# A change to a kernel

A Trainium2 kernel in raw Bass. Each change is traced through the code before it is run; then its result is given, and at the end why.

## The inputs

From the reference program:

~~~python
D_MODEL = 1024
BATCH = 1
SEQ = 512
DEPTH = 1
NSA_HEADS = 8
NSA_KV_GROUPS = 2
NSA_GROUP = NSA_HEADS // NSA_KV_GROUPS
NSA_HEAD_DIM = 64
ROPE_DIM = NSA_HEAD_DIM // 4
ROPE_THETA = 500000.0
CMP_BLOCK = 32
CMP_STRIDE = 16
CMP_HIDDEN = 256
SLC_BLOCK = 64
SLC_TOPK = 16
WINDOW = 512
Q_BLOCK = 128
RET_HEADS = 4
RET_QK_DIM = 128
RET_V_DIM = 256
RET_CHUNK = 128
RET_ROPE_THETA = 10000.0
D_FF = 2816
CONV_WIDTH = 3
EPS = 1e-6
NEG = -1e30
NSA_Q_W = NSA_HEADS * NSA_HEAD_DIM
NSA_KV_W = NSA_KV_GROUPS * NSA_HEAD_DIM
RET_QK_W = RET_HEADS * RET_QK_DIM
RET_V_W = RET_HEADS * RET_V_DIM
IN_SPLITS = (NSA_Q_W, 6 * NSA_KV_W, 3 * NSA_HEADS, RET_QK_W, RET_QK_W, RET_V_W, RET_V_W, 2 * D_MODEL)
IN_PROJ_W = sum(IN_SPLITS)
DEPTH_2 = 2
CHUNK = 64
PLE_DIM = 256
MIX_WIDTH = D_MODEL // 2
POOL_WINDOWS = (2, 4, 8, 16)
POOL_GROUPS = len(POOL_WINDOWS)
POOL_GROUP_DIM = MIX_WIDTH // POOL_GROUPS
ATTN_HEADS = 4
ATTN_HEAD_DIM = MIX_WIDTH // (2 * ATTN_HEADS)
N_BRANCHES = 3
def setup_inputs(seed=0):
    out = dict(first_inputs(seed))
    for name, value in second_inputs(seed + 1).items():
        if name != "x":
            out[name + "_2"] = value
    return out
def setup_inputs(seed=0):
    import zlib
    import numpy as np
    out = dict(_drawn_inputs(seed))
    spreads = {}
    factors = {'cmp_pe_k': 200.0,
     'cmp_pe_v': 8.0,
     'ret_gn_w': 6.121,
     'norm_ffn_w': 2.694,
     'ffn_conv_b': 4.808,
     'lam_k1_2': 5.075,
     'norm_ple_g_2': 3.775}
    for name, (base, spread) in spreads.items():
        noise = np.random.default_rng([zlib.crc32(name.encode()), seed]).standard_normal(out[name].shape)
        drawn = base * np.exp(spread * noise) if base else spread * noise
        out[name] = jnp.asarray(drawn.astype(out[name].dtype))
    for name, factor in factors.items():
        out[name] = (out[name] * factor).astype(out[name].dtype)
    return out
~~~

## The kernel

This version passes the check below. Parts that the changes do not touch are left out, as marked.

~~~python
from contextlib import ExitStack, contextmanager
import numpy as np
import concourse.bass as bass
from concourse import mybir
F32 = mybir.dt.float32
F32R = mybir.dt.float32r
ALU = mybir.AluOpType
ACT = mybir.ActivationFunctionType
AX = mybir.AxisListType
P = 128
S = 512
QT = S // P
D = 1024
KD = D // P
NEG = -1e30
EPS = 1e-6
UNIT = 8 * P
BLOCK = 2 * UNIT
LO_PARTS = 4
HEADS, KVG, DH = 8, 2, 64
CMP_BLOCK, CMP_STRIDE, CMP_HIDDEN = 32, 16, 256
NCMP = (S - CMP_BLOCK) // CMP_STRIDE + 1
ROPE_DIM, ROPE_THETA = DH // 4, 500000.0
RH, RDK, RDV, RET_THETA = 4, 128, 256, 10000.0
DFF = 2816
FT = DFF // P
LAYERS = 2
PH = 4
# ... lines 29 to 43 stand in the diff
U_FFN = U_MIX + MIX_UNITS
U_L = U_FFN + sum(2 * c + 8 for c in FFN_CHUNKS)
L_QK, L_MIX, L_MERGE = 4, 12, 28
# ... lines 47 to 52 left out
C1_MIX, C1_FFN, C1_FIN, C1_GN = 0, 8, 16, 24
# ... lines 54 to 62 left out
PAR_N = max(C1_N, C2_N)
K_ID, K_ONE, K_BD, K_CAUSAL, K_CHUNK = 0, 128, 256, 384, 512
# ... lines 65 to 68 left out
SWAP_NSA = [i + 8 if i < 8 else i - 8 if i < 16 else i for i in range(32)]
# ... lines 70 to 75 left out
    def now(self):
        return self.base + self.k
    def due(self, n=1):
        self.k += n
        return self.now()
    def up(self, n=1):
        self.k += n
        return n
# ... lines 84 to 94 left out
def build(nc, stream, xT, tab, decay, rope, par1, par2, pT, out):
    ctx = ExitStack()
    with ctx:
        def sb(name, shape, dt=F32):
            return ctx.enter_context(nc.sbuf_tensor(name, shape, dt))
        def sem(name):
            return ctx.enter_context(nc.semaphore(name))
        bank = [ctx.enter_context(nc.psum_tensor(f"bank{i}", [P, S], F32)) for i in range(2)]
        both = ctx.enter_context(nc.psum_tensor("both", [P, 2 * S], F32))
        bank += [both[:, 0:S], both[:, S:2 * S]]
        bank += [ctx.enter_context(nc.psum_tensor(f"bank{i}", [P, S], F32)) for i in range(4, 8)]
        scores = both[:, :].rearrange("p (e s) -> p e s", e=2)
        b_s0, b_s1, b_cmp, b_o, b_r0, b_r1 = bank[2:8]
        raw = sb("raw", [P, 2, BLOCK])
        w_hi = sb("w_hi", [P, 2, BLOCK], F32R)
        w_lo = sb("w_lo", [P, 2, BLOCK], F32R)
        a_hi = sb("a_hi", [P, KD, S], F32R)
        a_lo = sb("a_lo", [P, KD, S], F32R)
# ... lines 113 to 116 left out
        par = sb("par", [P, PAR_N])
        cst = sb("cst", [P, K_N])
        rstd = sb("rstd", [P, S])
        ssum = sb("ssum", [P, S])
# ... lines 121 to 123 left out
        tile_c = sb("tile_c", [P, S])[:, :]
        prob = sb("prob", [P, 2, S])
        pt = sb("pt", [P, 2, S])
        small = sb("small", [P, 64])
# ... lines 128 to 130 left out
        ones = cst[:, K_ONE:K_ONE + P]
        ones2 = cst[:, K_BD:K_BD + P]
        tile_a, tile_b, tile_d = ta[:, 16:], tb[:, 16:], td[:, 16:]
        eps = small[:, 60:61]
        decay_t = h[:, 0:4, :]
        rope_cn, rope_sn, rope_cr, rope_sr = (h[:, 4 + i, :] for i in range(4))
        def w1(at, n):
            return work[:, at:at + n]
        k_sw = [w1(g * S, S) for g in range(KVG)]
# ... lines 140 to 145 left out
        vc = w1(at + 32, P)
        gn = w1(at + 160, QT * 24).rearrange("p (i c) -> p i c", c=24)
# ... lines 148 to 150 left out
        hid = w1(at + 256, 128).rearrange("p (k c) -> p k c", c=64)
        hidden_rows = (tile_c, tile_b)
# ... lines 153 to 160 left out
        xc = rp[:, 0:992].rearrange("p (m g c) -> p m g c", g=2, c=NCMP)
# ... lines 162 to 166 left out
        hi_done = sem("unit_hi_done")
        lo_done = sem("unit_lo_done")
        unit_done = sem("unit_done")
        evac = sem("unit_evacuated")
# ... lines 171 to 176 stand in the diff
        gains_landed = sem("gains_landed")
        h_tile_ready = sem("h_tile_ready")
        operand_read = sem("operand_read")
        hi_tile_ready = sem("hi_tile_ready")
        x_square_ready = sem("x_square_ready")
# ... lines 182 to 186 left out
        a_tile_ready = sem("a_tile_ready")
        y_tile_ready = sem("y_tile_ready")
        squares_ready = sem("squares_ready")
        square_sum_done = sem("square_sum_done")
        root_ready = sem("root_ready")
        activated = sem("activated")
        to_activate = sem("to_activate")
        to_transpose = sem("to_transpose")
        transposed = sem("transposed")
        gelu_ready = sem("gelu_ready")
# ... lines 197 to 200 left out
        lower_half_copied = sem("lower_half_copied")
        value_rows_copied = sem("value_rows_copied")
        outputs_copied = sem("outputs_copied")
        query_turned = sem("query_turned")
        hidden_ready = sem("hidden_ready")
        compressed = sem("compressed")
        scores_ready = sem("scores_ready")
        max_ready = sem("max_ready")
        exp_ready = sem("exp_ready")
        probs_ready = sem("probs_ready")
        probs_transposed = sem("probs_transposed")
        probs_copied = sem("probs_copied")
# ... lines 213 to 218 left out
        vector_step = sem("vector_step")
# ... lines 220 to 223 left out
        def conv_unit_slot(j):
            return (j // 2) % 2, slice((j % 2) * UNIT, (j % 2 + 1) * UNIT)
        @block.sync
        def _(sp):
            sp.dma_start(par[:, 0:C1_FFN], par1[:, 0:C1_FFN]).then_inc(first_gain_landed, 16)
            for k in range(KD):
# ... lines 230 to 235 stand in the diff
                    sp.dma_start(raw[:, s], stream[g * 2 + s]).then_inc(landed[s], 16)
            for s in range(2):
                sp.wait_ge(lo_done, (GROUPS * 4 - 2 + 2 * s) * LO_PARTS)
                sp.dma_start(raw[:, s], stream[s]).then_inc(landed[s], 16)
            for s in range(2):
                sp.wait_ge(landed[s], 16 * (GROUPS + 1))
            for n in range(KD):
                sp.wait_ge(h_tile_ready, KD * (LAYERS - 1) + n + 1)
                sp.dma_start(out[:, n, :], h[:, n, :]).then_inc(out_stored, 16)
            sp.wait_ge(out_stored, 16 * KD)
        @block.gpsimd
        def _(pool):
            def lo_part(u, j):
                s, cols = conv_unit_slot(j)
                pool.wait_ge(hi_done, u + 1)
                for q in range(LO_PARTS):
# ... lines 252 to 267 stand in the diff
            def scale_output(t):
                pool.wait_ge(output_gated, 4 * t + 4)
                pool.wait_ge(root_inverted, t + 1)
                for e, cols in quarters():
                    pool.tensor_tensor(rg[:, e, cols], rg[:, e, cols], ssum[:, cols], ALU.mult)\
# ... lines 273 to 288 left out
        def _(act):
            def hi_part(u0, j):
                g4 = u0 + (j // 4) * 4
                j %= 4
                s, cols = conv_unit_slot(j)
                if j % 2 == 0:
                    act.wait_ge(landed[s], g4 * 4 + 16)
                act.wait_ge(unit_done, g4 + (j + 1))
                act.activation(w_hi[:, s, cols], raw[:, s, cols], ACT.Copy).then_inc(hi_done, 1)
            def ahead(u0, j):
                hi_part(u0, j + 3)
            pre, res = Count(), Count()
            tables = Count(1)
            sump, root = Count(), Count()
            mx, ex = Count(), Count()
            gelu = Count()
            ptp, ptr, pv = Count(), Count(), Count()
            def load_table(func):
                act.wait_ge(table_loaded, tables.now())
                act.activation(small[:, 54:55], small[:, 55:56], func)\
                    .then_inc(table_loaded, tables.up())
            def tile_root(dst, src, scale, load=True, floor=eps):
                if load:
                    load_table(ACT.Sqrt)
                act.wait_ge(square_sum_done, sump.due())
                act.activation(dst, src, ACT.Sqrt, bias=floor, scale=scale)\
                    .then_inc(root_ready, root.up())
            def square(k, scale=1.0):
                act.activation(m[:, k, :], h[:, k, :], ACT.Square, scale=scale).then_inc(x_square_ready, 1)
            def operand_hi(k, gain):
                act.activation(a_hi[:, k, :], h[:, k, :], ACT.Copy, scale=gain).then_inc(hi_tile_ready, 1)
            act.dma_start(raw[:, 0, 0:UNIT], stream[0, :, 0:UNIT]).then_inc(first_unit_landed, 16)
# ... lines 321 to 365 stand in the diff
                    ins = act.activation(dst, src, ACT.Exp, bias=small[:, b:b + 1], scale=last_scale,
                                         accum_out=small[:, b + 4:b + 5])
                ins.then_inc(exp_ready, ex.up())
            def copy_transposed(parts):
                act.wait_ge(values_added, pv.due())
                act.wait_ge(probs_transposed, ptp.due())
                for dst, src in parts:
                    ins = act.activation(dst, src, ACT.Copy)
                ins.then_inc(probs_copied, ptr.up())
            def lower_half():
                act.wait_ge(values_added, pv.now() + 1)
                act.activation(tile_a[0:DH, :], b_o[DH:P, :], ACT.Copy).then_inc(lower_half_copied, 1)
# ... lines 378 to 382 left out
            def value_rows(e, src):
                act.wait_ge(product_ready, rps.now())
                act.activation(rv[:, :, e * P:(e + 1) * P], src[:, :].rearrange("p (a f) -> p a f", f=P),
                               ACT.Copy).then_inc(value_rows_copied, 1)
# ... lines 387 to 541 left out
        def _(pe):
            pe.sem_inc(unit_done, 4)
            pe.sem_inc(values_added, 1)
            a_rdy, y_rdy = Count(), Count()
            sums, sump = Count(), Count()
            tin, tout = Count(), Count()
            cx, cp = Count(), Count()
# ... lines 549 to 551 left out
            def product(dst, w, rhs_hi, rhs_lo, nk, first=None, start=True, stop=True, ks=None, read=None):
                s, c0 = w
                for k in (range(nk) if ks is None else ks):
                    if first is not None:
                        first(k)
                    cols = slice(c0 + k * P, c0 + (k + 1) * P)
# ... lines 558 to 564 left out
            def unit(u0, j, lag, dsts, rhs, nk, first=None, start=True, stop=True, read=None):
                s, cols = conv_unit_slot(j)
                pe.wait_ge(lo_done, u0 * LO_PARTS + (j + 1) * LO_PARTS)
                pe.wait_ge(evac, u0 + (j + 5 - lag))
                hi, lo = rhs
                for o, dst in enumerate(dsts):
                    ins = product(dst, (s, cols.start + o * nk * P), hi, lo, nk,
                                  first if o == 0 else None, start, stop, read=read)
                ins.then_inc(unit_done, 1)
            def a_op(n=S):
                return (lambda k: a_hi[:, k, :]), (lambda k: a_lo[:, k, :])
            def y_op(at=0):
                return (lambda k: y_hi[:, at + k, :]), (lambda k: y_lo[:, at + k, :])
            def next_a(k):
                pe.wait_ge(a_tile_ready, a_rdy.due())
            def next_y(k):
                pe.wait_ge(y_tile_ready, y_rdy.due())
            def square_sum(dst=None, w=None, src=None):
                pe.wait_ge(squares_ready, sums.due())
                pe.matmul((b_r1 if dst is None else dst)[:, :], ones if w is None else w,
                                  ssum[:, :] if src is None else src, start=True, stop=True)\
                                      .then_inc(square_sum_done, sump.up())
            def transposes(dst, src, n=QT):
# ... lines 588 to 590 left out
                ins.then_inc(transposed, tout.up())
            pe.wait_ge(ones_landed, 16)
            def simple(u0, j, banks=2, first=None, nk=8):
                unit(u0, j, banks, [bank[j % banks][:, :]], a_op(), nk, first)
            def bank4(j):
                return bank[(j + 2) % 4][:, :]
            def result_transposes(u0, j, dst, src):
                pe.wait_ge(evac, u0 + (j + 5))
# ... lines 599 to 629 stand in the diff
                    pe.matmul(dst, x_hi, w_hi[:, s, w], start=q == 0 and k == 0, stop=False)
                    pe.matmul(dst, x_lo, w_hi[:, s, w], start=False, stop=False)
                    ins = pe.matmul(dst, x_hi, w_lo[:, s, w], start=False, stop=q == 3 and k == 3)
                ins.then_inc(unit_done, 1)
# ... lines 634 to 640 stand in the diff
            def compress(kv):
                pe.wait_ge(hidden_ready, kv + 1)
                w2 = par[:, C1_W2 + kv * 128:C1_W2 + (kv + 1) * 128].rearrange("p (k d) -> p k d", d=DH)
                for g in range(KVG):
                    for k in range(2):
                        hc = hid[:, k, g * NCMP:(g + 1) * NCMP]
                        if kv == 0:
                            ins = pe.matmul(b_r0[g * DH:(g + 1) * DH, 0:NCMP], w2[:, k, :], hc,
                                            start=k == 0, stop=k == 1)
                        else:
# ... lines 651 to 667 stand in the diff
                pe.wait_ge(query_turned, KVG * (t + 1))
                def ret_scores(a, dst):
                    pe.matmul(dst[:, 0:S - a * P], rk[:, a * P:(a + 1) * P], rq[:, a * P:S],
                                     start=True, stop=True).then_inc(product_ready, rps.up())
                def ret_transposes(dst, src):
# ... lines 673 to 684 left out
                def attention_scores(j):
                    g, i = j // QT, j % QT
                    n = (i + 1) * P
                    rows = slice(g * DH, (g + 1) * DH)
                    cols = slice(i * P, (i + 1) * P)
# ... lines 690 to 695 left out
                def attention_transposes(j):
                    pe.wait_ge(probs_ready, prb.due())
                    for a in range(j % QT + 1):
                        pe.transpose(b_s0[:, a * P:(a + 1) * P], prob[:, 0, a * P:(a + 1) * P], ident)
                        pe.transpose(b_s1[:, a * P:(a + 1) * P], prob[:, 1, a * P:(a + 1) * P], ident)
                    pe.transpose(b_cmp[0:NCMP, 0:P], pc[:, 0:NCMP], ident)\
                        .then_inc(probs_transposed, ptp.up())
                def attention_values(j):
                    g, i = j // QT, j % QT
                    if i == 0:
                        pe.wait_ge(attention_out_read, ofree.due())
                    col = slice(i * P, (i + 1) * P)
                    pe.matmul(b_o[0:DH, col], vc[:, g * DH:(g + 1) * DH], ptc, start=True, stop=False,
                              skip_group_check=True)
                    for a in range(i + 1):
                        for half in range(2):
                            rows = slice(half * DH, (half + 1) * DH)
                            ins = pe.matmul(b_o[rows, col], v_sw[g][:, a, rows], pt[:, half, a * P:(a + 1) * P],
                                            start=half == 1 and a == 0, stop=a == i, skip_group_check=True)
                    ins.then_inc(values_added, pv.up())
                def retention_products(j):
# ... lines 717 to 730 left out
                    if j == 5:
                        pe.wait_ge(product_read, rfree.due())
                        pe.wait_ge(value_rows_copied, 2 * t + 2)
                        ret_values(0, b_r0)
                        ret_values(1, b_r1)
                    if j == 6:
                        pe.wait_ge(outputs_copied, 2 * t + 2)
                        pe.wait_ge(retention_input_ready, rin.due())
# ... lines 739 to 744 stand in the diff
                        attention_transposes(j)
                attention_scores(0)
                for j in range(RET_UNITS):
                    unit(u0, j, 2, [bank[j % 2][:, :]], a_op(), 8, lambda k, j=j: beside(j, k))
                    if j == 7:
                        square_sum()
# ... lines 751 to 758 left out
            def together(u0, ways, late, rhs, nk, first, lags=()):
                hi, lo = rhs
                for part in (range(nk - late), range(nk - late, nk)):
                    for j in range(ways):
                        s, cols = conv_unit_slot(j)
                        if part[0] == 0:
                            pe.wait_ge(lo_done, u0 * LO_PARTS + (j + 1) * LO_PARTS)
                            pe.wait_ge(evac, u0 + (j + 5 - (lags[j] if j < len(lags) else 4)))
                        ins = product(bank4(j), (s, cols.start), hi, lo, nk, first if j == 0 else None,
                                      ks=part)
                        if part[0] > 0:
                            ins.then_inc(unit_done, 1)
# ... lines 771 to 778 left out
            pairs(U_YA, YA_UNITS, y_op(8), 4, lambda k: pe.wait_ge(attention_out_rounded, KVG * (k + 1)))
# ... lines 780 to 785 left out
            singles(U_MIX, MIX_UNITS, ((lambda k: y_hi[:, merged[k], :]), (lambda k: y_lo[:, merged[k], :])),
                    first=next_y, ways=2, late=4)
# ... lines 788 to 892 left out
        def _(dve):
# ... lines 894 to 906 left out
            def bank4(j):
                return bank[(j + 2) % 4][:, :]
            def leave(u0, j, ins):
                ins.then_inc(evac, 1)
                V.wait_ge(evac, u0 + (j + 5))
            def arrive(u0, j):
                V.wait_ge(vector_step, steps.now())
                V.wait_ge(unit_done, u0 + (j + 5))
            def scaled(dst, src, u0, j):
                arrive(u0, j)
                leave(u0, j, V.tensor_tensor(dst, src, rstd[:, :], ALU.mult))
# ... lines 918 to 926 left out
            def operand_tile(k, g_col):
                g = par[:, g_col + k:g_col + k + 1]
                V.tensor_scalar(a_hi[:, k, :], h[:, k, :], g, None, ALU.mult)\
                    .then_inc(vector_step, steps.up())
                V.wait_ge(vector_step, steps.now())
                V.scalar_tensor_tensor(out=a_lo[:, k, :], in0=h[:, k, :], scalar=g,
                                                in1=a_hi[:, k, :], op0=ALU.mult, op1=ALU.subtract)\
                                                    .then_inc(a_tile_ready, a_rdy.up())
                V.wait_ge(a_tile_ready, a_rdy.now())
            def square_tile(k, last, tmp=tile_a):
# ... lines 937 to 939 left out
                if k:
                    ins = V.tensor_tensor(ssum[:, :], ssum[:, :], tmp, ALU.add)
                    if last:
                        ins.then_inc(squares_ready, sums.up())
                        V.wait_ge(squares_ready, sums.now())
# ... lines 945 to 947 left out
            def rms():
                V.wait_ge(root_ready, root.due())
                V.reciprocal(rstd[:, :], rstd[:, :]).then_inc(vector_step, steps.up())
                V.wait_ge(vector_step, steps.now())
            def rope_in(src, u0, j, swap):
                scaled(tile_a, src, u0, j)
                V.sem_inc(wait_placed, 1)
                V.stream_shuffle(tile_b, tile_a, swap).then_inc(vector_step, steps.up())
            def rope_out(dst, cos, sin):
                V.wait_ge(vector_step, steps.now())
                V.tensor_tensor(tile_b, tile_b, sin, ALU.mult).then_inc(vector_step, steps.up())
                V.tensor_tensor(tile_a, tile_a, cos, ALU.mult).then_inc(vector_step, steps.up())
                V.wait_ge(vector_step, steps.now())
                return V.tensor_tensor(dst, tile_a, tile_b, ALU.add)
            V.memset(small[:, :], 0.0).then_inc(vector_step, steps.up())
# ... lines 963 to 965 left out
            V.memset(vc, 0.0).then_inc(vector_step, steps.up())
            V.memset(ptc, 0.0).then_inc(vector_step, steps.up())
            V.wait_ge(vector_step, steps.now())
# ... lines 969 to 994 stand in the diff
                    .then_inc(vector_step, steps.up())
                V.wait_ge(vector_step, steps.now())
                V.tensor_copy(xc_hi[kv], xc).then_inc(vector_step, steps.up())
                V.wait_ge(vector_step, steps.now())
                V.tensor_tensor(xc_lo[kv], xc, xc_hi[kv], ALU.subtract)\
                    .then_inc(y_tile_ready, y_rdy.up())
                V.wait_ge(y_tile_ready, y_rdy.now())
            def values(j):
# ... lines 1003 to 1044 stand in the diff
                V.wait_ge(scores_ready, score.due())
                diag = scores[:, :, i * P:n]
                V.tensor_tensor(diag, diag, mask.unsqueeze(1).to_broadcast([P, 2, P]), ALU.add)\
                    .then_inc(vector_step, steps.up())
                if cmp:
                    V.tensor_tensor(b_cmp[:, 0:NCMP], b_cmp[:, 0:NCMP],
                                    cst[:, K_CMPA + i * NCMP:K_CMPA + (i + 1) * NCMP], ALU.add)\
# ... lines 1052 to 1095 left out
            def unit_in(t, j):
                u0 = t * RET_UNITS + U_RET
                src = bank[j % 2][:, :]
# ... lines 1099 to 1117 left out
            def attention_out(t, g):
                rows = slice(g * DH, (g + 1) * DH)
# ... lines 1120 to 1131 left out
            def inverse_root(t, quarter):
                if quarter == 0:
                    V.wait_ge(root_ready, root.due())
                cols = slice(quarter * P, (quarter + 1) * P)
# ... lines 1136 to 1143 left out
            def output_lo(t):
                V.wait_ge(output_rounded, 2 * t + 2)
                for e in range(2):
                    V.scalar_tensor_tensor(out=y_lo[:, 2 * t + e, :], in0=rg[:, e, :],
                                           scalar=small[:, 24 + e:25 + e], in1=y_hi[:, 2 * t + e, :],
                                           op0=ALU.mult, op1=ALU.subtract).then_inc(y_tile_ready, y_rdy.up())
                V.wait_ge(y_tile_ready, y_rdy.now())
            def outputs_in(t):
                V.wait_ge(outputs_copied, 2 * t + 2)
                rps.due(2)
                V.tensor_tensor(tile_c, rq, rk, ALU.add).then_inc(retention_input_ready, rin.up())
                V.wait_ge(retention_input_ready, rin.now())
            def slot(t, j):
                last = t - 1 if t > 0 else None
                step_maxima(j)
                if j == 7 and t < RH - 1:
                    next_query(t + 1)
                if j > 0 and j != 6:
# ... lines 1162 to 1168 stand in the diff
                    attention_out(t, 0)
                if last is not None and j == 1:
                    V.wait_ge(output_gated, 4 * last + 4)
                if j == 1:
                    rope_out(rq, rope_cr, rope_sr).then_inc(vector_step, steps.up())
                if j == 2:
                    rope_out(rk, rope_cr, rope_sr).then_inc(retention_input_ready, rin.up())
# ... lines 1176 to 1192 left out
                if j == 7:
# ... lines 1194 to 1201 left out
                    V.tensor_tensor(tile_a, rq, rq, ALU.mult).then_inc(vector_step, steps.up())
                    V.tensor_tensor(ssum[:, :], rk, rk, ALU.mult).then_inc(vector_step, steps.up())
# ... lines 1204 to 1617 left out
def _tables():
# ... lines 1619 to 1624 left out
    half = ROPE_DIM // 2
# ... lines 1626 to 1657 left out
def _unit(w, tiles):
    out = np.zeros((P, 8, P), np.float32)
    for at, (k, n) in enumerate(tiles):
        part = w[k * P:(k + 1) * P, n * P:(n + 1) * P]
        out[:, at, :part.shape[1]] = part
    return out.reshape(P, UNIT)
def _full(w, n, k0=0, nk=8):
    return _unit(w, [(k0 + k, n) for k in range(nk)])
def _cols(w, tiles):
    return np.asarray(w).reshape(tiles, P).T
def _stream(x):
    units = []
    w = x["w_in"][0]
    at = np.cumsum([0, 512, 768, 24, 512, 512, 1024, 1024, 2048])
    q_nsa, kv, g_nsa, q_ret, k_ret, v_ret, g_ret, g_m = (w[:, a:b] for a, b in zip(at[:-1], at[1:]))
    heads = q_nsa.reshape(D, HEADS, DH)
    q_nsa = np.concatenate([heads[:, [t, HEADS // 2 + t]].reshape(D, P) for t in range(4)], axis=1)
    perm = np.concatenate([np.r_[16 * j:16 * j + 16, 64 + 16 * j:80 + 16 * j] for j in range(4)])
    perm = np.concatenate([hd * RDK + perm for hd in range(RH)])
# ... lines 1677 to 1686 stand in the diff
    def two(w, j, nk):
        return _unit(w, [(k, 2 * j + o) for o in range(2) for k in range(nk)])
    rows = x["w_nsa_branch"][0].reshape(HEADS, DH, D)
    w_nsa = np.concatenate([rows[[t, HEADS // 2 + t]].reshape(P, D) for t in range(4)])
    units += [two(w_nsa, j, 4) for j in range(4)]
# ... lines 1692 to 1694 left out
    up, down, t0 = x["w_ffn_up"][0], x["w_ffn_down"][0], 0
# ... lines 1696 to 1722 left out
    both = np.stack(units).reshape(UNITS // 2, 2, P, UNIT)
# ... lines 1724 to 1734 left out
    for kv, (pe, w2) in enumerate((("cmp_pe_k", "cmp_w2_k"), ("cmp_pe_v", "cmp_w2_v"))):
# ... lines 1736 to 1774 left out
~~~

## The check

Each version is built for the chip and then run in the instruction-level simulator with its race detector on. The run must end, and the outputs must be finite and agree with the reference within bounds. A version can fail by a data race, a semaphore race, a deadlock, NaN or inf, wrong values, a read of memory that it has not written, or a refusal by the build. The simulator fills memory that was never written with NaN and refuses most reads of bytes that still belong to an earlier tile.

## Change 1, to the kernel above

~~~diff
--- before.py
+++ after.py
@@ -29,15 +29,16 @@
 POOL_WINDOWS = (2, 4, 8, 16)
 DFF2 = 4096
 PLE = 256
-NSA_UNITS = 12
-CMP_UNITS = 8
+NSA_UNITS = 20
 RET_UNITS = 8
 YA_UNITS = 4
 YB_UNITS = 16
 MIX_UNITS = 8
 FFN_CHUNKS = (8, 8, 6)
-U_CMP = NSA_UNITS
-U_RET = U_CMP + CMP_UNITS
+NSA_BANK = {u: n for n, u in enumerate((0, 1, 2, 3, 4, 6, 8, 10, 12, 14, 16))}
+U_GATES, U_QUERY = 10, (8, 12, 14, 16)
+U_HIDDEN = (5, 7, 9, 11), (13, 15, 17, 18)
+U_RET = NSA_UNITS
 U_YA = U_RET + RH * RET_UNITS
 U_YB = U_YA + YA_UNITS
 U_MIX = U_YB + YB_UNITS
@@ -171,6 +172,10 @@
         x_tile_landed = [sem(f"x_tile_landed_{k}") for k in range(KD)]
         x_landed = sem("x_landed")
         ones_landed = sem("ones_landed")
+        first_lo_done = sem("first_lo_done")
+        first_hi_ready = sem("first_hi_ready")
+        compress_input_copied = sem("compress_input_copied")
+        hidden_copied = sem("hidden_copied")
         first_gain_landed = sem("first_gain_landed")
         constants_landed = sem("constants_landed")
         tables_landed = sem("tables_landed")
@@ -230,6 +235,7 @@
                 sp.dma_start(h[:, k, :], xT[:, k, :]).then_inc(x_tile_landed[k], 16)
             sp.dma_start(raw[:, 0, UNIT:], stream[0, :, UNIT:]).then_inc(landed[0], 16)
             sp.dma_start(raw[:, 1], stream[1]).then_inc(landed[1], 16)
+            sp.wait_ge(first_lo_done, 1)
             with sp.Fori(1, GROUPS) as g:
                 for s in range(2):
                     sp.wait_ge(lo_done, g * (4 * LO_PARTS) + (2 * s - 2) * LO_PARTS)
@@ -252,16 +258,18 @@
                     part = slice(cols.start + q * UNIT // LO_PARTS, cols.start + (q + 1) * UNIT // LO_PARTS)
                     pool.tensor_tensor(w_lo[:, s, part], raw[:, s, part], w_hi[:, s, part],
                                        ALU.subtract).then_inc(lo_done, 1)
-            with pool.Fori(0, U_RET // 4) as g:
-                for j in range(4):
-                    lo_part(g * 4 + j, j)
+            pool.sem_inc(lo_done, LO_PARTS)
+            for u in range(1, U_RET - 1):
+                lo_part(u, u % 4)
+            pool.wait_ge(hi_done, U_RET)
+            pool.sem_inc(lo_done, LO_PARTS)
             for j in range(3):
                 lo_part(U_RET + j, j)
             def quarters():
                 return [(e, slice(c * S // 2, (c + 1) * S // 2)) for e in range(2) for c in range(2)]
             def gate_output(t):
                 pool.wait_ge(activated, t + 2)
-                pool.wait_ge(squares_ready, t + 1)
+                pool.wait_ge(squares_ready, t + 2)
                 for e, cols in quarters():
                     pool.tensor_tensor(rg[:, e, cols], rg[:, e, cols], (rq, rk)[e][:, cols], ALU.mult)\
                         .then_inc(output_gated, 1)
@@ -321,45 +329,67 @@
             act.dma_start(cst[:, K_ONE:K_BD], tab[:, K_ONE:K_BD]).then_inc(ones_landed, 16)
             act.wait_ge(first_unit_landed, 16)
             act.activation(w_hi[:, 0, 0:UNIT], raw[:, 0, 0:UNIT], ACT.Copy).then_inc(hi_done, 1)
+            act.wait_ge(first_gain_landed, 16)
             for k in range(KD):
                 act.wait_ge(x_tile_landed[k], 16)
-                square(k)
+                act.activation(a_hi[:, k, :], h[:, k, :], ACT.Copy, scale=par[:, C1_MIX + k:C1_MIX + k + 1])\
+                    .then_inc(first_hi_ready, 1)
             act.wait_ge(landed[0], 16)
             hi_part(0, 1)
+            for k in range(KD):
+                if k == KD // 2:
+                    hi_part(0, 2)
+                square(k)
             act.dma_start(par[:, C1_FFN:C1_N], par1[:, C1_FFN:C1_N]).then_inc(parameters_landed, 16)
             act.dma_start(cst[:, 0:K_ONE], tab[:, 0:K_ONE]).then_inc(constants_landed, 16)
             act.dma_start(cst[:, K_BD:], tab[:, K_BD:]).then_inc(constants_landed, 16)
             for i in range(LAYERS):
                 act.dma_start(mix_gain[:, i * KD:(i + 1) * KD], par2[i, :, C2_MIX:C2_MIX + KD])\
                     .then_inc(gains_landed, 16)
-            hi_part(0, 2)
+            ahead(0, 0)
             act.wait_ge(to_activate, pre.due())
             act.sem_inc(table_loaded, 1)
+            load_table(ACT.Sqrt)
             act.wait_ge(x_used, 1)
             act.dma_start(h[:, 0:4, :], decay).then_inc(tables_landed, 16)
             act.dma_start(h[:, 4:8, :], rope).then_inc(tables_landed, 16)
-            tile_root(rstd[:, :], b_r1[:, :], 1.0 / D)
+            tile_root(rstd[:, :], b_r1[:, :], 1.0 / D, load=False)
             def run(u0, n):
                 for j in range(n):
                     ahead(u0, j)
-            run(0, NSA_UNITS)
-            act.wait_ge(to_activate, pre.due())
-            act.activation(gn, gn, ACT.Sigmoid).then_inc(activated, res.up())
-            for j in range(CMP_UNITS):
-                if j in (4, 7):
-                    load_table(ACT.Gelu_apprx_tanh)
-                    kv = j // 6
-                    act.wait_ge(evac, U_CMP + kv * 4 + 8)
-                    act.activation(hidden_rows[kv][0:KVG * NCMP, 0:CMP_HIDDEN],
-                                   hidden_rows[kv][0:KVG * NCMP, 0:CMP_HIDDEN], ACT.Gelu_apprx_tanh)\
-                        .then_inc(gelu_ready, gelu.up())
-                ahead(U_CMP, j)
-            load_table(ACT.Exp)
+            def compress_input(kv):
+                act.wait_ge(evac, kv + 5)
+                if kv:
+                    act.wait_ge(y_tile_ready, 1)
+                t16 = (tile_c, tile_d)[kv].rearrange("p (c r) -> p c r", r=CMP_STRIDE)
+                for g in range(KVG):
+                    for par_ in range(2):
+                        for half in range(2):
+                            src = t16[g * DH:(g + 1) * DH, half:half + NCMP, par_::2]
+                            act.activation(xc[par_ * DH:(par_ + 1) * DH, 8 * half:8 * half + 8, g, :],
+                                           src.rearrange("p c r -> p r c"), ACT.Copy)\
+                                .then_inc(compress_input_copied, 1)
+            def hidden_gelu(kv):
+                load_table(ACT.Gelu_apprx_tanh)
+                act.wait_ge(hidden_copied, kv + 1)
+                rows = hidden_rows[kv][0:KVG * NCMP, 0:CMP_HIDDEN]
+                act.activation(rows, rows, ACT.Gelu_apprx_tanh).then_inc(gelu_ready, gelu.up())
             def turn_query(t):
                 for g in range(KVG):
                     act.activation(q_turned[g * DH:(g + 1) * DH, :], m[(1 - g) * DH:(2 - g) * DH, t + 3, :],
                                    ACT.Copy).then_inc(query_turned, 1)
-            turn_query(0)
+            for j in range(1, NSA_UNITS):
+                ahead(0, j)
+                if j in (1, 3):
+                    compress_input(j // 2)
+                if j == 12:
+                    hidden_gelu(0)
+                if j == 14:
+                    act.wait_ge(to_activate, pre.due())
+                    act.activation(gn, gn, ACT.Sigmoid).then_inc(activated, res.up())
+                    turn_query(0)
+            hidden_gelu(1)
+            load_table(ACT.Exp)
             def softmax_step(parts, last_scale):
                 act.wait_ge(max_ready, mx.due())
                 for n, (dst, src, b) in enumerate(parts):
@@ -599,31 +629,35 @@
                 for i in range(QT):
                     ins = pe.transpose(dst[:, i * P:(i + 1) * P], src[:, i * P:(i + 1) * P], ident)
                 ins.then_inc(transposed, tout.up())
-            def x_tile(k):
-                if k > 0:
-                    pe.wait_ge(x_square_ready, k)
-                    pe.matmul(b_r1[:, :], ones, m[:, k - 1, :], start=k == 1, stop=False,
-                              skip_group_check=True)
-                next_a(k)
-            for j in range(NSA_UNITS):
-                unit(0, j, 4, [bank4(j)], a_op(), 8 if j < 11 else 1, x_tile if j == 0 else None)
+            def first_unit(j, first=None, between=None):
+                s, cols = conv_unit_slot(j)
+                pe.wait_ge(hi_done, j + 1)
+                pe.wait_ge(evac, j + 1)
+                for k in range(KD):
+                    if first is not None:
+                        first(k)
+                    w = w_hi[:, s, cols.start + k * P:cols.start + (k + 1) * P]
+                    pe.matmul(bank4(j), w, a_hi[:, k, :], start=k == 0, stop=False)
+                    pe.matmul(bank4(j), w, a_lo[:, k, :], start=False, stop=False)
+                if between is not None:
+                    between()
                 if j == 0:
-                    pe.wait_ge(x_square_ready, KD)
-                    pe.matmul(b_r1[:, :], ones, m[:, KD - 1, :], start=False, stop=True,
-                              skip_group_check=True).then_inc(square_sum_done, sump.up())
-                if j == 3:
-                    pe.wait_ge(constants_landed, 32)
-                    result_transposes(0, 2, b_r0, prob[:, 0, :])
-                if j == 4:
-                    result_transposes(0, 3, b_cmp, prob[:, 1, :])
-            result_transposes(0, 10, b_r0, prob[:, 0, :])
+                    pe.wait_ge(first_lo_done, 1)
+                else:
+                    pe.wait_ge(lo_done, (j + 1) * LO_PARTS)
+                for k in range(KD):
+                    w = w_lo[:, s, cols.start + k * P:cols.start + (k + 1) * P]
+                    ins = pe.matmul(bank4(j), w, a_hi[:, k, :], start=False, stop=k == KD - 1)
+                ins.then_inc(unit_done, 1)
+            for j in range(4):
+                first_unit(j, next_a if j == 0 else None, square_sum if j == 2 else None)
             def hidden_unit(kv, q):
-                j = kv * 4 + q
-                s, cols = conv_unit_slot(j)
-                pe.wait_ge(lo_done, (U_CMP + j + 1) * LO_PARTS)
+                u = U_HIDDEN[kv][q]
+                s, cols = conv_unit_slot(u % 4)
+                pe.wait_ge(lo_done, (u + 1) * LO_PARTS)
                 if q == 0:
-                    pe.wait_ge(evac, U_CMP + 3 + kv)
-                dst = bank[kv][0:KVG * NCMP, 0:CMP_HIDDEN]
+                    pe.wait_ge(y_tile_ready, y_rdy.due())
+                dst = (b_o, b_r1)[kv][0:KVG * NCMP, 0:CMP_HIDDEN]
                 for k in range(4):
                     w = slice(cols.start + k * CMP_HIDDEN, cols.start + (k + 1) * CMP_HIDDEN)
                     x_hi, x_lo = (x[kv][:, 4 * q + k].rearrange("p g c -> p (g c)") for x in (xc_hi, xc_lo))
@@ -634,7 +668,7 @@
             def hidden_transposes(kv):
                 pe.wait_ge(gelu_ready, cx.due())
                 for k in range(2):
-                    ins = pe.transpose(b_cmp[:, k * 64:k * 64 + KVG * NCMP],
+                    ins = pe.transpose((b_cmp, b_r0)[kv][:, k * 64:k * 64 + KVG * NCMP],
                                        hidden_rows[kv][0:KVG * NCMP, k * P:(k + 1) * P],
                                        ident[0:KVG * NCMP, 0:KVG * NCMP])
                 ins.then_inc(transposed, tout.up())
@@ -651,17 +685,27 @@
                             ins = pe.matmul(b_r1[0:NCMP, g * DH:(g + 1) * DH], hc, w2[:, k, :],
                                             start=k == 0, stop=k == 1)
                 ins.then_inc(compressed, cp.up())
-            pe.wait_ge(y_tile_ready, y_rdy.due())
-            for q in range(4):
-                hidden_unit(0, q)
-            pe.wait_ge(y_tile_ready, y_rdy.due())
-            for q in range(4):
-                hidden_unit(1, q)
-                if q == 1:
+            for u in range(4, NSA_UNITS - 1):
+                if u in NSA_BANK:
+                    unit(u - u % 4, u % 4, 8, [bank4(NSA_BANK[u])], a_op(), 8)
+                else:
+                    kv = 0 if u in U_HIDDEN[0] else 1
+                    hidden_unit(kv, U_HIDDEN[kv].index(u))
+                if u == 4:
+                    pe.wait_ge(constants_landed, 32)
+                    result_transposes(0, 2, b_r0, prob[:, 0, :])
+                    result_transposes(0, 3, b_cmp, prob[:, 1, :])
+                if u == 12:
+                    result_transposes(0, U_GATES, b_r0, prob[:, 0, :])
+                if u == 14:
                     hidden_transposes(0)
-            compress(0)
-            hidden_transposes(1)
-            compress(1)
+                if u == 16:
+                    compress(0)
+            pe.wait_ge(hi_done, NSA_UNITS)
+            pe.wait_ge(lo_done, NSA_UNITS * LO_PARTS)
+            s, cols = conv_unit_slot(NSA_UNITS - 1)
+            pe.matmul(b_cmp[:, 64:128], w_hi[:, s, cols.start:cols.start + P], a_hi[:, 0, 0:64],
+                      start=True, stop=True).then_inc(unit_done, 1)
             for t in range(RH):
                 u0 = t * RET_UNITS + U_RET
                 pe.wait_ge(to_transpose, tin.due())
@@ -739,6 +783,8 @@
                         pe.matmul(b_r0[:, :], ones, tile_c, start=True, stop=True)\
                             .then_inc(product_ready, rps.up())
                 def beside(j, k):
+                    if (t, j) == (0, 0) and k in (2, 5):
+                        (hidden_transposes if k == 2 else compress)(1)
                     if k == 3 and j > 2:
                         retention_products(j - 1)
                     if k == (5 if j % QT > 1 else 6):
@@ -969,26 +1015,31 @@
             V.memset(eps_squared, EPS * EPS).then_inc(vector_step, steps.up())
             V.memset(eps, EPS).then_inc(to_activate, pre.up())
             V.wait_ge(to_activate, pre.now())
+            V.wait_ge(hi_done, 1)
+            V.tensor_tensor(w_lo[:, 0, 0:UNIT], raw[:, 0, 0:UNIT], w_hi[:, 0, 0:UNIT], ALU.subtract)\
+                .then_inc(first_lo_done, 1)
             V.wait_ge(first_gain_landed, 16)
             for k in range(KD):
-                V.wait_ge(x_tile_landed[k], 16)
-                operand_tile(k, C1_MIX)
-            V.wait_ge(x_square_ready, KD)
+                V.wait_ge(first_hi_ready, k + 1)
+                V.scalar_tensor_tensor(out=a_lo[:, k, :], in0=h[:, k, :], scalar=par[:, C1_MIX + k:C1_MIX + k + 1],
+                                       in1=a_hi[:, k, :], op0=ALU.mult, op1=ALU.subtract)\
+                    .then_inc(a_tile_ready, a_rdy.up())
+            for k in range(1, KD):
+                V.wait_ge(x_square_ready, k + 1)
+                if k > 1:
+                    V.wait_ge(vector_step, steps.now())
+                ins = V.tensor_tensor(ssum[:, :], m[:, 0, :] if k == 1 else ssum[:, :], m[:, k, :], ALU.add)
+                if k < KD - 1:
+                    ins.then_inc(vector_step, steps.up())
+            ins.then_inc(squares_ready, sums.up())
+            V.wait_ge(squares_ready, sums.now())
+            V.wait_ge(a_tile_ready, a_rdy.now())
             V.tensor_copy(small[:, 20:21], h[:, 0, 0:1]).then_inc(x_used, 1)
             rms()
             V.wait_ge(constants_landed, 32)
             V.wait_ge(parameters_landed, 16)
-            for kv in range(2):
-                scaled(tile_a, bank4(kv), 0, kv)
-                t16 = tile_a.rearrange("p (c r) -> p c r", r=CMP_STRIDE)
-                for g in range(KVG):
-                    for par_ in range(2):
-                        for half in range(2):
-                            src = t16[g * DH:(g + 1) * DH, half:half + NCMP, par_::2]
-                            V.tensor_copy(xc[par_ * DH:(par_ + 1) * DH, 8 * half:8 * half + 8, g, :],
-                                               src.rearrange("p c r -> p r c"))\
-                                                   .then_inc(vector_step, steps.up())
-                V.wait_ge(vector_step, steps.now())
+            def compress_operand(kv):
+                V.wait_ge(compress_input_copied, 8 * kv + 8)
                 pe_ = par[:, C1_PE + 16 * kv:C1_PE + 16 * kv + 16]
                 xf = xc.rearrange("p m g c -> p m (g c)")
                 V.tensor_tensor(xf, xf, pe_.unsqueeze(2).to_broadcast([P, 16, 2 * NCMP]), ALU.add)\
@@ -1003,42 +1054,54 @@
                 V.wait_ge(transposed, tout.due())
                 V.tensor_copy(v_sw[j - 2], (b_r0, b_cmp)[j - 2][:, :].rearrange("p (a f) -> p a f", f=P))\
                     .then_inc(vector_step, steps.up())
-            for j in (2, 3):
-                scaled(prob[:, j - 2, :], bank4(j), 0, j)
+            def passed(u):
+                V.sem_inc(evac, 1)
+                V.wait_ge(evac, u + 5)
+            def hidden_in(kv):
+                arrive(0, U_HIDDEN[kv][3])
+                V.tensor_copy(hidden_rows[kv][0:KVG * NCMP, 0:CMP_HIDDEN],
+                              (b_o, b_r1)[kv][0:KVG * NCMP, 0:CMP_HIDDEN]).then_inc(hidden_copied, 1)
+                V.wait_ge(hidden_copied, kv + 1)
+            def hidden_out(kv):
+                V.wait_ge(transposed, tout.due())
+                V.tensor_copy(hid[:, :, 0:KVG * NCMP],
+                              (b_cmp, b_r0)[kv][:, 0:128].rearrange("p (k c) -> p k c", c=64)[:, :, 0:KVG * NCMP])\
+                    .then_inc(hidden_ready, 1)
+                V.wait_ge(hidden_ready, kv + 1)
+            for j, dst in enumerate((tile_c, tile_d, prob[:, 0, :], prob[:, 1, :])):
+                scaled(dst, bank4(j), 0, j)
+            compress_operand(0)
+            V.wait_ge(tables_landed, 32)
+            def rope_unit(u, dst):
+                rope_in(bank4(NSA_BANK[u]), 0, u, SWAP_NSA)
+                rope_out(dst, rope_cn, rope_sn).then_inc(vector_step, steps.up())
+            rope_unit(4, k_sw[0])
+            passed(5)
             values(2)
-            V.wait_ge(tables_landed, 32)
-            for j in range(4, 10):
-                dst = k_sw[j - 4] if j < 6 else m[:, 3 + j - 6, :]
-                rope_in(bank4(j), 0, j, SWAP_NSA)
-                rope_out(dst, rope_cn, rope_sn).then_inc(vector_step, steps.up())
-                if j == 4:
-                    values(3)
-            scaled(prob[:, 0, :], bank4(10), 0, 10)
-            arrive(0, 11)
-            leave(0, 11, V.tensor_copy(small[:, 21:22], bank4(11)[:, 0:1]))
+            values(3)
+            compress_operand(1)
+            rope_unit(6, k_sw[1])
+            passed(7)
+            rope_unit(U_QUERY[0], m[:, 3, :])
+            passed(9)
+            scaled(prob[:, 0, :], bank4(NSA_BANK[U_GATES]), 0, U_GATES)
+            passed(11)
+            hidden_in(0)
+            rope_unit(U_QUERY[1], m[:, 4, :])
+            passed(13)
             V.wait_ge(transposed, tout.due())
             V.tensor_copy(gn, b_r0[:, :].rearrange("p (i c) -> p i c", c=P)[:, :, 0:24])\
                 .then_inc(to_activate, pre.up())
             V.wait_ge(to_activate, pre.now())
-            def hidden_in(kv):
-                arrive(U_CMP, kv * 4 + 3)
-                V.tensor_copy(hidden_rows[kv][0:KVG * NCMP, 0:CMP_HIDDEN],
-                              bank[kv][0:KVG * NCMP, 0:CMP_HIDDEN]).then_inc(evac, 4)
-                V.wait_ge(evac, U_CMP + kv * 4 + 8)
-            def hidden_out(kv):
-                V.wait_ge(transposed, tout.due())
-                V.tensor_copy(hid[:, :, 0:KVG * NCMP],
-                              b_cmp[:, 0:128].rearrange("p (k c) -> p k c", c=64)[:, :, 0:KVG * NCMP])\
-                    .then_inc(hidden_ready, 1)
-                V.wait_ge(hidden_ready, kv + 1)
-            hidden_in(0)
+            rope_unit(U_QUERY[2], m[:, 5, :])
+            passed(15)
             hidden_out(0)
-            hidden_in(1)
+            rope_unit(U_QUERY[3], m[:, 6, :])
             V.wait_ge(compressed, cp.due())
             V.tensor_copy(kc[:, 0:NCMP], b_r0[:, 0:NCMP]).then_inc(vector_step, steps.up())
-            hidden_out(1)
-            V.wait_ge(compressed, cp.due())
-            V.tensor_copy(vc[0:NCMP, :], b_r1[0:NCMP, 0:P]).then_inc(vector_step, steps.up())
+            for u in (17, 18, 19):
+                passed(u)
+            hidden_in(1)
             V.wait_ge(activated, res.due())
             def maxima(i, mask, scale, cmp=0):
                 n = (i + 1) * P
@@ -1162,7 +1225,12 @@
                     unit_in(t, j - 1)
                 elif j == 0 and last is not None:
                     unit_in(last, 7)
+                if (t, j) == (0, 0):
+                    hidden_out(1)
                 step_probs(t, j)
+                if (t, j) == (0, 0):
+                    V.wait_ge(compressed, cp.due())
+                    V.tensor_copy(vc[0:NCMP, :], b_r1[0:NCMP, 0:P]).then_inc(vector_step, steps.up())
                 if last is not None and j == 0:
                     attention_out(last, 1)
                 if j == 4:
@@ -1677,10 +1745,13 @@
     q_ret, k_ret = q_ret[:, perm], k_ret[:, perm]
     groups = [np.concatenate([kv[:, s * P + g * DH:s * P + (g + 1) * DH] for s in pair], axis=1)
               for pair in ((3, 5), (2, 4)) for g in range(KVG)]
-    units += [_full(kv, n) for n in (0, 1)] + [_full(w, 0) for w in groups]
-    units += [_full(q_nsa, n) for n in range(4)] + [_full(g_nsa, 0), np.zeros((P, UNIT), np.float32)]
-    for w1 in (x["cmp_w1_k"][0], x["cmp_w1_v"][0]):
-        units += [_unit(w1, [(4 * q + k, n) for k in range(4) for n in range(2)]) for q in range(4)]
+    hidden = [_unit(w1, [(4 * q + k, n) for k in range(4) for n in range(2)])
+              for w1 in (x["cmp_w1_k"][0], x["cmp_w1_v"][0]) for q in range(4)]
+    units += [_full(kv, 0), _full(kv, 1), _full(groups[0], 0), _full(groups[1], 0)]
+    units += [_full(groups[2], 0), hidden[0], _full(groups[3], 0), hidden[1]]
+    units += [_full(q_nsa, 0), hidden[2], _full(g_nsa, 0), hidden[3]]
+    units += [_full(q_nsa, 1), hidden[4], _full(q_nsa, 2), hidden[5]]
+    units += [_full(q_nsa, 3), hidden[6], hidden[7], np.zeros((P, UNIT), np.float32)]
     for hd in range(RH):
         units += [_full(q_ret, hd), _full(k_ret, hd), _full(v_ret, 2 * hd), _full(v_ret, 2 * hd + 1)]
         units += [_full(g_m, 2 * hd), _full(g_ret, 2 * hd), _full(g_ret, 2 * hd + 1), _full(g_m, 2 * hd + 1)]
~~~

### Trace

1. Inventory, in diff order.
- Constants: 20 NSA units, `NSA_BANK`, `U_HIDDEN`, `U_RET = 20`.
- Semaphores: `first_lo_done`, `first_hi_ready`, `compress_input_copied`, `hidden_copied`.
- SP: waits `first_lo_done` before the stream loop.
- Pool: unrolled `lo_part`, two plain increments of `lo_done`, `squares_ready` threshold t + 2.
- ACT: first `a_hi` tiles, squares later, `compress_input` into `xc`, `hidden_gelu`, new order.
- PE: `first_unit`, hidden units in `b_o`/`b_r1`, a main loop with lag 8, a dummy unit 19 in `b_cmp`, and part of compression 1 moved beside retention.
- DVE: first `w_lo`, `a_lo`, the `ssum` sum, `passed`, `rope_unit`, `hidden_in`/`hidden_out`, moved `vc` copy.
- Host: stream order.

2. Host order against `U_HIDDEN`. The list gives k 0, v 1, groups 2 and 3, group 4, hidden0 at 5, group 6, hidden1 at 7, q0 at 8, hidden2 at 9, gates at 10, hidden3 at 11, q1 at 12, hidden4 at 13, q2 at 14, hidden5 at 15, q3 at 16, hidden6 at 17, hidden7 at 18, zeros at 19. It matches `(5, 7, 9, 11), (13, 15, 17, 18)` and `U_QUERY`.

3. First unit. ACT writes `w_hi` unit 0 after `first_unit_landed`. DVE waits `hi_done` 1 and writes `w_lo` unit 0, then raises `first_lo_done`, which PE awaits at j = 0. SP refills raw slot 0 at g = 1, s = 0 after `first_lo_done` 1 and `lo_done` 8. Pool's opening 4 plus the four parts of unit 1 make 8, so both halves have been read. The refill is guarded.

4. First operands. ACT writes `a_hi[k]` after the gain and x tile land; DVE waits `first_hi_ready` k + 1 and writes `a_lo[k]`; PE's `next_a` waits `a_tile_ready` k + 1. That wait covers both operands. For the squares, DVE waits `x_square_ready` k + 1, k = 1 to 7, and chains through `vector_step`. `square_sum` at unit 2 waits `squares_ready` 1. The extra sum also accounts for t + 2 in `gate_output`.

5. What does `evac` start at? `leave` adds one and waits `u0 + (j + 5)`; for unit 0 that is 5 after one increment. The initial increment is in left-out lines, but with u0 = 0, j = 0 the value before is 4. `first_unit` waits 1, 2, 3, 4, all met at the start, and writes `bank4(0..3)` = banks 2, 3, 0, 1, unused before.

6. Main loop. `unit(u - u % 4, u % 4, 8, [bank4(NSA_BANK[u])], ...)` waits `evac` at u + 5 - 8 = u - 3, which stands for unit u - 8 having been read.
- u = 4: n = 4, bank (4 + 2) % 4 = 2, last owner unit 0. Needed 5, waited 1.
- u = 6: bank 3, owner unit 1. Needed 6, waited 3.
- u = 8: bank 0, owner unit 2. Needed 7, waited 5.
- u = 10: bank 1, owner unit 3. Needed 8, waited 7.
- u = 12: bank 2, owner unit 4. Needed 9, waited 9.
- u = 14: owner unit 6, needed 11, waited 11. u = 16: owner unit 8, needed 13, waited 13.
The lag fits from 12 on. Does something else cover the first four?

7. For 6, 8 and 10: at u == 4 PE runs `result_transposes(0, 2, ...)` and `(0, 3, ...)`, whose `pe.wait_ge(evac, u0 + (j + 5))` asks 7 and 8. Every later PE instruction therefore follows the reads of units 0 to 3. Those three close there, but the two calls stand after unit 4's matmuls.

8. For unit 4, another chain must be sought. PE waits `lo_done` 20, from Pool's `lo_part(4)`, which waits `hi_done` 5, from ACT's `hi_part(0, 4)`. ACT reaches it by `ahead(0, 1)`, before `compress_input(0)` with its `evac` 5 wait. It waits `landed[0]` 32 and `unit_done` 5; the former comes from SP, behind `lo_done` 8, the latter from PE. Earlier ACT waits include `x_used`, raised before `rms()`, and `square_sum_done`. ACT's `root_ready` goes towards DVE; DVE then runs the reciprocal, waits constants and parameters, and only then executes `scaled(tile_c, bank4(0), 0, 0)`. Nothing returns from that read to ACT, Pool, SP or PE before unit 4.

9. So unit 4's start matmul into bank 2 and DVE's read of unit 0 in bank 2 are unordered. DVE could be delayed by `constants_landed` or `parameters_landed` while PE goes on. The PSUM page of the Trainium skill says that a TensorE write and a VectorE access on one bank and quadrant together is a hardware error, and must be guarded with a semaphore by bank. Even without an exact overlap in time, no semaphore joins the pair.

10. Pool's last `pool.sem_inc(lo_done, LO_PARTS)`. Before it Pool waits `hi_done` 20. That comes from ACT after `unit_done` 20, meaning unit 15 finished, so unit 18's four subtractions may still be in flight. The PSUM page of the Trainium skill says that a sequencer increment can fire before earlier engine work completes. PE's wait for unit 18 is 76 and could then be met early. This is a second suspicion, but later in the run and dependent on how a plain increment is ordered.

11. `passed(u)`. Each preceding `leave` or `passed` has waited its own count, so 9 becomes 10 at u = 5, 11 becomes 12 at 7, and 21 becomes 24 over 17 to 19. No `evac` increment is pending, so these counts stay definite.

12. Hidden path. `compress_input(1)` waits `y_tile_ready` 1 before overwriting `xc`, after DVE's reads of set 0. `hidden_in(0)` overwrites `tile_c` after DVE has waited for the ACT copies. `kc` is read from `b_r0` before `hidden_in(1)`, whose `hidden_copied` leads to `gelu_ready` 2 and then the transposes into `b_r0`; `arrive` there also waits `vector_step`. The dummy matmul in `b_cmp` follows `compress(0)`, which waits `hidden_ready` 1. No wait cycle appears: unit 4 waits for none of DVE's reads of units 0 to 3, and unit 5 needs `y_tile_ready`, which DVE raises after units 0 to 3.

13. Weighing. The bank 2 pair at unit 4 comes first and lacks an order on every schedule, even if normal timing gives right values. The `lo_done` increment is later and less certain. The forecast is a data race reported on bank 2 between PE's unit 4 write and DVE's read of unit 0.

Verdict before the run: it fails with a data race (chance of passing: 13 in 100).

### Result

The version failed with a data race.

~~~text
PsumBankConflict: PSUM bank conflict (core 0): PE WRITE(both) and the earlier DVE READ(both) both use PSUM bank 2, partitions 0-31, and nothing orders them: the earlier instruction is DVE instruction #27 and engine PE is only synchronized with DVE instructions through #25.
Prior Instruction I-13029 : DVE TensorTensor wait:S[unit_done]>=5 out=[dt.float32@tile_c_set:[[512, 128], [1, 512]]] in=[dt.float32@both_set:[[1024, 128], [1, 512]], dt.float32@rstd_set:[[512, 128], [1, 512]]] op=AluOpType.mult  update:S[unit_evacuated]++1
Current Instruction I-2607 :  PE Matmult wait:S[unit_evacuated]>=1 out=[dt.float32@both_set:[[1024, 128], [1, 512]]] in=[dt.float32r@a_hi_set:[[4096, 128], [1, 512]], dt.float32r@w_hi_set:[[4096, 128], [1, 128]]] start_tensor_calc=True stop_tensor_calc=False tile_size=(128, 128) tile_position=(0, 0) 
~~~

## Trying a fix

Steps 6, 8 and 9 found it. `unit_evacuated` at least 1 is unit 4's wait, 4 + 0 + 5 - 8, while the DVE read awaiting `unit_done` 5 is unit 0's. Unit 4 needs count 5. Step 10's plain `lo_done` increment is the second slip mended.

~~~diff
--- before.py
+++ after.py
@@ -262,4 +262,5 @@
             for u in range(1, U_RET - 1):
                 lo_part(u, u % 4)
+            pool.wait_ge(lo_done, (U_RET - 1) * LO_PARTS)
             pool.wait_ge(hi_done, U_RET)
             pool.sem_inc(lo_done, LO_PARTS)
@@ -688,5 +689,5 @@
             for u in range(4, NSA_UNITS - 1):
                 if u in NSA_BANK:
-                    unit(u - u % 4, u % 4, 8, [bank4(NSA_BANK[u])], a_op(), 8)
+                    unit(u - u % 4, u % 4, min(8, u // 2 + 2), [bank4(NSA_BANK[u])], a_op(), 8)
                 else:
                     kv = 0 if u in U_HIDDEN[0] else 1
~~~

The lags become 4, 5, 6, 7, 8, 8, 8, so units 4 to 16 wait for 5, 6, 7, 8, 9, 11, 13, each the read of the bank's last owner. DVE reaches those reads without unit 4, so no cycle appears. Pool's wait for 76 equals 4 plus 18 times 4, which its own work supplies. The remaining risk is a fault in left-out lines, such as shared scratch or `kc`, that the first race hid. Chance of passing: 73 in 100.

The patched version failed with a data race.

~~~text
RaceCondition: Single-core race (core 0)
READ(work) without proper synchronization with prior op WRITE(work) which is DVE instruction #89, but this READ is only synchronized with DVE instructions through #88.
Prior Instruction I-13195 : DVE TensorCopy wait:S[compressed]>=2 out=[dt.float32@work_set+4384:[[4896, 31], [1, 128]]] in=[dt.float32@bank7_set:[[512, 31], [1, 128]]]  update:S[vector_step]++1
Current Instruction I-2969 :  PE Matmult wait:S[attention_out_read]>=1 out=[dt.float32@bank5_set:[[512, 64], [1, 128]]] in=[dt.float32@work_set+4768:[[4896, 128], [1, 128]], dt.float32@work_set+4384:[[4896, 128], [1, 64]]] start_tensor_calc=True stop_tensor_calc=False tile_size=(128, 64) tile_position=(0, 0) 
~~~

### A second try, on top of the first

The run shows the bank 2 fault gone; another that it hid now shows. DVE instruction #89 waits for `compressed` 2 and copies `b_r1` (bank 7) into `vc`, raising only `vector_step`. PE's I-2969 is the first matmul of `attention_values(0)` into `b_o` (bank 5), with `vc` and `ptc` as operands; PE is ordered only through #88. Change 1 placed the copy after `step_probs(0, 0)`, so the `probs_ready` increment for which `attention_transposes(0)` waits likely precedes it. The repair must put the copy, complete, before that increment. Moving it between `hidden_out(1)` and `step_probs`, with a `vector_step` wait, does so without a new semaphore. PE issues `compress(1)` at k = 5 and the transposes at k = 6, so DVE can wait for `compressed` there.

~~~diff
--- before.py
+++ after.py
@@ -1229,8 +1229,8 @@
                 if (t, j) == (0, 0):
                     hidden_out(1)
-                step_probs(t, j)
-                if (t, j) == (0, 0):
                     V.wait_ge(compressed, cp.due())
                     V.tensor_copy(vc[0:NCMP, :], b_r1[0:NCMP, 0:P]).then_inc(vector_step, steps.up())
+                    V.wait_ge(vector_step, steps.now())
+                step_probs(t, j)
                 if last is not None and j == 0:
                     attention_out(last, 1)
~~~

PE's wait for `probs_ready` now follows a completed `vc` copy, so the first value matmul is ordered behind it. The new wait for `compressed` 2 comes before DVE raises `probs_ready`, but PE needs only `hidden_ready` 2 for that compression, already raised by `hidden_out(1)`, so no cycle is seen. The `vector_step` totals stay in program order. What remains is a later fault in left-out lines that this race hid. Chance of passing: 82 in 100.

The patched version passed the check.

The pass confirms the bank lags and the `vc` order in the simulator; the patched version was not run on a chip. The patch cures both races. It gives up the overlap of `step_probs(0, 0)` with `compress(1)`. No run tested Pool's wait for 76 alone, so it is not proven. "The new wait for `compressed` 2" is an old wait moved; the new one is on `vector_step`. That `probs_ready` carries the order rests on left-out lines, as "likely" says. The first try's "DVE reaches those reads without unit 4" holds for the reads of units 0 to 3 only: the waits of units 12, 14 and 16 are for the reads of units 4, 6 and 8, and change 1 already had those three waits. The second try's "must" is too strict: a wait by PE, before `attention_values(0)`, for an increment raised by the `vc` copy would order the pair too, with the copy left where change 1 put it.

## Why change 1 failed

The rule for the first race is the one that step 9 takes from the Trainium skill's PSUM page: two engines on one bank and quadrant need a semaphore. Before the change, `unit(0, j, 4, [bank4(j)], ...)` gave unit 4 a wait for 0 + 4 + 5 - 4 = 5, the count that DVE's read of unit 0 raises.

By that page an overlap on a chip raises PSUM_COLLISION and can corrupt the read, and a late DVE would read unit 4's sums. Whether the two overlap in time is not run.

The rule for the second race is that a reader on another engine needs a wait for an increment raised by the write itself or by later work ordered behind it. Before the change the `vc` copy stood ahead of all the softmax steps, so DVE's increments in those steps came after it. Moved behind `step_probs(0, 0)`, it raised only `vector_step`, which orders DVE's own work in the printed lines.

The trace in hindsight. Steps 6 to 9 decided the first race. Step 6's counts recompute correctly (1, 3, 5, 7, 9, 11, 13), step 7's transposes do cover units 6, 8 and 10, and step 8 isolates unit 4, the pair reported.

Step 5 inferred the initial `evac` value of 4 from the printed wait in `leave`, since the increment itself stands in left-out lines; `S[unit_evacuated]>=1` does not test it.

Step 10's second suspicion is not settled by the runs, since the first try already put a wait before Pool's plain increment. The arithmetic stands: 72 + 4 = 76. For a wait for at least a count, an increment that the wait did not count is safe when it is ordered after the wait or after the increments that the wait counted. The patched version gives the second order.

The `vc` copy moved beside `step_probs` was listed in step 1 but never tested against its reader in `attention_values`. The first try missed it too, and its run reported that race. That try put the remaining risk in left-out lines, but the moved copy and its reader are both printed.

To carry over. When a change alters the order of units, their PSUM banks or the lag, recompute for each bank user the evacuation count of that bank's previous owner. A constant lag that is right in the steady state can be too weak for the first trips. When a copy moves past an increment that its reader waits for, find the reader and check that it still waits for the copy or for work ordered behind it.
